# A change to a kernel

A Trainium2 kernel in raw Bass. Each change is traced through the code before it is run; then its result is given, and at the end why.

## The inputs

From the reference program:

~~~python
D_MODEL = 2048
BATCH = 1
SEQ = 256
DEPTH = 1
ATTN_WIDTH = D_MODEL // 2
ATTN_HEAD_DIM = 128
N_ATTN_HEADS = ATTN_WIDTH // ATTN_HEAD_DIM
SSM_WIDTH = D_MODEL - ATTN_WIDTH
SSM_HEAD_DIM = 64
N_SSM_HEADS = SSM_WIDTH // SSM_HEAD_DIM
N_SSM_GROUPS = 2
SSM_HEADS_PER_GROUP = N_SSM_HEADS // N_SSM_GROUPS
D_STATE = 128
SSM_CONV = 4
SSM_CHUNK = 256
SSM_CONV_CH = SSM_WIDTH + 2 * N_SSM_GROUPS * D_STATE
MOBA_BLOCK = 256
MOBA_TOPK = 3
MOBA_Q_CHUNK = 32
REL_BUCKETS = 32
REL_MAX_DIST = 128
FFN_DIM = 5632
FFN_CONV = 3
IN_COLS = 3 * ATTN_WIDTH + 2 * SSM_WIDTH + 2 * N_SSM_GROUPS * D_STATE + N_SSM_HEADS
EPS = 1e-6
GRID_W = 64
MEM_LEN = 256
NA_HEADS = 8
NA_HEAD_DIM = 128
NA_WIDTH = NA_HEADS * NA_HEAD_DIM
NA_ROWS_MAX = 8
NA_COLS = 16
MLA_HEADS = 8
MLA_Q_RANK = 512
MLA_KV_RANK = 256
MLA_NOPE_DIM = 128
MLA_ROPE_DIM = 64
MLA_V_DIM = 128
MLA_QK_DIM = MLA_NOPE_DIM + MLA_ROPE_DIM
MLA_WIDTH = MLA_HEADS * MLA_V_DIM
ROPE_THETA = 10000.0
Q_BLOCK = 128
X_HEADS = 4
def setup_inputs(seed=0):
    out = dict(first_inputs(seed))
    for name, value in second_inputs(seed + 1).items():
        if name != "x":
            out[name + "_2"] = value
    return out
def setup_inputs(seed=0):
    import zlib
    import numpy as np
    out = dict(_drawn_inputs(seed))
    spreads = {}
    factors = {'norm_mix_g': 2.761,
     'conv_ssm_b': 8.0,
     'd_skip': 4.111,
     'ssm_norm_g': 3.47,
     'norm_ffn_g': 3.278,
     'conv_ffn_b': 8.0,
     'ln_mix_2': 2.926,
     'q_norm_2': 8.0,
     'kv_norm_2': 4.916,
     'na_out_norm_2': 5.122,
     'mla_out_norm_2': 5.479,
     'ln_mem_2': 8.0,
     'mem_norm_2': 8.0,
     'ln_ffn_2': 5.037,
     'final_norm_2': 2.789}
    for name, (base, spread) in spreads.items():
        noise = np.random.default_rng([zlib.crc32(name.encode()), seed]).standard_normal(out[name].shape)
        drawn = base * np.exp(spread * noise) if base else spread * noise
        out[name] = __import__('jax').numpy.asarray(drawn.astype(out[name].dtype))
    for name, factor in factors.items():
        out[name] = (out[name] * factor).astype(out[name].dtype)
    return out
~~~

## The kernel

This version passes the check below. Parts that the changes do not touch are left out, as marked.

~~~python
from contextlib import ExitStack
import numpy as np
import concourse.bass as bass
from concourse import mybir
F32 = mybir.dt.float32
F32R = mybir.dt.float32r
I32 = mybir.dt.int32
ALU = mybir.AluOpType
ACT = mybir.ActivationFunctionType
AX_X = mybir.AxisListType.X
P = 128
D = 2048
S = 256
FF = 5632
FC = FF // P
EPS = 1e-6
MASKED = -3.0e38
TILE = 2048
HALF = TILE // 2
RAW = 4
SLOTS = 4
# ... lines 22 to 35 left out
H0 = {k: 2 * v for k, v in T0.items()}
# ... lines 37 to 39 left out
G0, _g = {}, 0
for _name, _n in GROUPS:
    G0[_name] = _g
    _g += _n
ADA_ORDER = [1, 0, 2, 4, 3, 5]
ADA_PSUM = 7
# ... lines 46 to 84 left out
def moba_at(u):
    return AL0["moba"] + u if u < 2 else AL0["moba2"] + u - 2
def tmp_before(name):
    return TMP0[name]
K0 = {"mem": 0, "mix": 4, "ffn": 8, "lnmix": 12, "qkv": 20, "lnmem": 22, "lnffn": 26}
NORM = {_n: _i + 1 for _i, _n in enumerate(["mem", "mix", "mixs", "moba", "ffn", "lnmix", "qkv", "na", "mla",
# ... lines 91 to 95 left out
           11: ["rot", H0["ukv"]], **{_i: [H0["ukv"] + _i - 11] for _i in range(12, 18)},
           18: [H0["wa2"] + 3], 19: [H0["wa2"] + 4], 20: [H0["wa2"] + 5, H0["wa2"] + 6],
           **{_i: [H0["wa2"] + _i - 14] for _i in range(21, 32)}}
def ssm_until(h):
    return H0["qkv"] + 6 + 26 * h // 16
def moba_until(i):
    if i < 8:
# ... lines 103 to 109 stand in the diff
            return n0 + (n1 - n0) * (h - a) // (b - a)
def block_program(nc, stream, ada, xT, memT, vecs, consts, onehot, relb, rpb_dram, fin_row, out, rel_small,
                  rel_dram, k_dram, v_dram):
    ctx = ExitStack()
    with ctx:
        def sb(name, shape, dt=F32):
            return ctx.enter_context(nc.sbuf_tensor(name, shape, dt))
        def sem(name):
            return ctx.enter_context(nc.semaphore(name))
        raw = sb("raw", [P, RAW, TILE])
        w_hi = sb("w_hi", [P, SLOTS, HALF], F32R)
        w_lo = sb("w_lo", [P, SLOTS, HALF], F32R)
        res = sb("res", [P, 16, S])
        a_both = sb("a_both", [P, 16, 2, S], F32R)
        a_hi, a_lo = a_both[:, :, 0, :], a_both[:, :, 1, :]
# ... lines 125 to 130 left out
        mod = sb("mod", [P, 6, 16])
        small = sb("small", [P, 64])
# ... lines 133 to 139 left out
        ada_acc = arena[:, 11264:13312]
# ... lines 141 to 151 left out
        bias = work[:, 0:1024].rearrange("p (r n) -> p r n", r=2)
# ... lines 153 to 159 left out
        ps = ctx.enter_context(nc.psum_tensor("ps", [P, 8, 512], F32))
# ... lines 161 to 166 left out
        row_a, row_b, row_c = rstd[:, 0:S], rstd[:, S:2 * S], rstd[:, 2 * S:3 * S]
# ... lines 168 to 189 left out
        def ffn_pair(p):
            return work[:, 2048 + p % 4 * 512:2560 + p % 4 * 512].rearrange("p (c t) -> p c t", t=S)
        def early(k):
            return arena[:, 10240 + k * S:10240 + (k + 1) * S]
        def ada_part(p):
            return ps[:, 4 + 2 * p:6 + 2 * p, :].rearrange("p b n -> p (b n)")
# ... lines 196 to 203 left out
        half_used = sem("half_used")
        evac = [sem("evac0"), sem("evac1")]
# ... lines 206 to 208 left out
        dve_step = sem("dve_step")
        fold_ready, dts_ready, zsq_ready = sem("fold_ready"), sem("dts_ready"), sem("zsq_ready")
        tmp_ready, ah_ready, al_ready = sem("tmp_ready"), sem("ah_ready"), sem("al_ready")
# ... lines 212 to 228 left out
            sem("seg_ready"), sem("seg_summed"), sem("decay_ready"), sem("m_ready"),
            sem("y_ready"), sem("y_done"))
        rot_ready, rot_done = sem("rot_ready"), sem("rot_done")
        out_ready, out_scaled, s_out = sem("out_ready"), sem("out_scaled"), sem("s_out")
        s_gain, rt_ready, rt_copied = sem("s_gain"), sem("rt_ready"), sem("rt_copied")
        last_y, fsq_ready, fin_ready = sem("last_y"), sem("fsq_ready"), sem("fin_ready")
        sq2_ready, sq2_done = sem("sq2_ready"), sem("sq2_done")
# ... lines 236 to 241 stand in the diff
        fg_ready, hsq_ready, gs_ready = sem("fg_ready"), sem("hsq_ready"), sem("gs_ready")
        def col(name, i=0, n=1):
            return vec[:, V0[name] + i:V0[name] + i + n]
        def const(name, a=0, b=None):
            width = dict(CONST)[name]
            return con[:, C0[name] + a:C0[name] + (width if b is None else b)]
        def acc(G):
            return ps[:, 2 * (G % 2):2 * (G % 2) + 2, :].rearrange("p b (c t) -> p (b c) t", t=S)
# ... lines 250 to 257 left out
        def ada_slot(n):
            at = ADA_AT[n] - 15360
            return arena[:, ADA_AT[n]:ADA_AT[n] + 1024] if at < 0 else work[:, 3072 + at:4096 + at]
        def head_out(u, chunks):
            if chunks == 1:
                return ps[:, 6 + u % 2:7 + u % 2, 0:S]
            return acc(u)[:, 0:chunks, :]
# ... lines 265 to 270 left out
        def _(sp):
            def stream_tile(t, first=False, i=None, step=4):
                if not first:
                    sp.wait_ge(lo_ready, 2 * t - 2 * RAW + 2 if i is None else i * 2 * step + (2 * t - 2 * RAW + 2))
                sp.dma_start(raw[:, t % RAW], stream[t if i is None else i * step + t])\
                  .then_inc(raw_landed[t % RAW], 16)
            def ada_row(n):
                if ADA_LAST[n] is not None:
                    sp.wait_ge(ada_used, ADA_LAST[n] + 1)
                if n == ADA_Z:
                    sp.wait_ge(sq2_done, 4)
                if ADA_AT[n] == 10240 and n < ADA_Q + 4:
                    sp.wait_ge(gram_ready, 2)
                if ADA_AT[n] == 15360 and n < ADA_Q + 4:
                    sp.wait_ge(al_ready, al_before("mix") + 4)
                if n == ADA_X:
                    sp.wait_ge(r_ready, NORM["mixs"])
                sp.dma_start(ada_slot(n), ada[n]).then_inc(ada_landed[ADA_SEM[n]], 16)
# ... lines 289 to 303 left out
            for t in range(4, T0["up"]):
# ... lines 305 to 309 left out
                if 14 <= t < 18:
                    q = t - 14
                    sp.dma_start(res[:, 4 * q:4 * q + 4, :], xT[:, 4 * q:4 * q + 4, :]).then_inc(s_res[q], 16)
# ... lines 313 to 321 left out
            with sp.Fori(0, 8) as g:
                for s in range(8):
                    stream_tile(101 + s, i=g, step=8)
                    if s % 2 == 0:
                        n = g * 4 + (160 + s // 2)
                        sp.wait_ge(ada_used, n - 1)
                        sp.dma_start(ada_slot(160 + s // 2 % 2), ada[n]).then_inc(ada_landed[s // 2 % 2], 16)
# ... lines 329 to 355 left out
        def _(pool):
            pool.memset(ones[:, :], 1.0).then_inc(ones_ready, 1)
            def low_part(h, i=None):
                pool.wait_ge(hi_ready, h + 1 if i is None else i * 8 + (h + 1))
                pool.tensor_tensor(w_lo[:, h % SLOTS], raw_half(h), w_hi[:, h % SLOTS].bitcast(F32),
                                   ALU.subtract).then_inc(lo_ready, 1)
# ... lines 362 to 367 left out
        def _(act):
# ... lines 369 to 380 left out
            def his(base, n, h=None):
                for i in range(n):
                    hi(h, base + i)
# ... lines 384 to 408 left out
            def exp_head(u):
                act.wait_ge(max_ready, u + 1)
                src = logit[:, u % 2, :] if u < 16 else ps[:, 4 + u % 2, :]
                for qt in range(2):
                    ins = act.activation(prob[:, u % 2, qt * S:(qt + 1) * S], src[:, qt * S:(qt + 1) * S],
                                         ACT.Exp, bias=small[:, 4 * (u % 2) + qt:4 * (u % 2) + qt + 1],
                                         scale=1.0 if u < 16 else 192 ** -0.5,
# ... lines 416 to 451 left out
            def mix_operand(q):
# ... lines 453 to 455 left out
                for j in range(4):
                    c = 4 * q + j
                    ins = act.activation(t[:, j, :], t[:, j, :], ACT.Identity, bias=mod[:, 1, c:c + 1],
                                         scale=mod[:, 0, c:c + 1])
# ... lines 460 to 528 left out
            for j in range(2):
# ... lines 530 to 533 left out
                act.activation(z_r[:, 4 * j:4 * j + 4, :], acc(G), ACT.Silu).then_inc(evac[G % 2], 1)
# ... lines 535 to 538 left out
            def qkv_out(g):
# ... lines 540 to 543 left out
                if g < 4:
                    act.copy(region(0, 16)[:, 4 * g:4 * g + 4, :], acc(G)).then_inc(evac[G % 2], 1)
# ... lines 546 to 548 left out
            def mixs_high(q):
                act.wait_ge(y_scaled, q + 1)
                act.wait_ge(half_used, hq + 46 + 2 * q)
                act.copy(a_hi[:, 8 + 4 * q:12 + 4 * q, :], z_r[:, 4 * q:4 * q + 4, :]).then_inc(ah_ready, 1)
# ... lines 553 to 604 left out
            beside(moba_until(15), H0["wa"])
# ... lines 606 to 609 left out
                    else:
                        G = G0[name] + q
                        act.wait_ge(evac[G % 2], G // 2 + 1)
                return wait
            ha, hu = H0["wa"], H0["up"]
            his(ha + 3, 1)
            for q in range(3):
# ... lines 617 to 636 stand in the diff
                act.activation(conv[:, par, 0:2, :], conv[:, par, 0:2, :], ACT.Silu).then_inc(silu_ready, 1)
            def hidden_high(name, n):
                if name == "down":
                    act.wait_ge(hid_ready, min(2 * n + 2, 22))
                elif n <= 10:
                    for G in (G0["gu"] + 2 * n, G0["gu"] + 2 * n + 1):
                        act.wait_ge(evac[G % 2], G // 2 + 1)
                act.wait_ge(half_used, H0[name] + (2 * n - 6 if n < 2 else 4 * (n - 1)))
                quad, a = n % 11, (n % 2) * 4
                act.copy(a_hi[:, a:a + 4, :], hidden[:, 4 * quad:4 * quad + 4, :]).then_inc(hs_ready, 1)
# ... lines 647 to 657 left out
            def second_sums(name, g, i=None):
                halves = H0[name] + 8 * g + 8
                act.wait_ge(half_used, halves if i is None else i * 16 + halves)
                taken = g - 1 if name == "up" else 22 + g - 3
                if taken > 0:
                    act.wait_ge(two_added, taken if i is None else i * 2 + taken)
# ... lines 664 to 679 left out
            def with_gain(name, q, gain):
                if q >= 2:
                    act.wait_ge(al_ready, al_before(name) + q - 1)
                k = tmp_before(name) + q
                gained(tmp_of(k), res[:, 4 * q:4 * q + 4, :], gain).then_inc(tmp_ready, 1)
# ... lines 685 to 723 left out
            act.wait_ge(sq2_done, K0["qkv"] + 2)
# ... lines 725 to 731 left out
            def side(i):
                if i == 2:
                    act.wait_ge(tmp_ready, t_qkv + 1)
                    act.wait_ge(half_used, hw2 + 58)
                    act.copy(a_hi[:, 8:12, :], ckv_r[:, 0:4, :]).then_inc(ah_ready, 1)
                if i == 3:
                    act.wait_ge(tmp_ready, t_qkv + 2)
                    act.wait_ge(half_used, hw2 + 59)
                    act.copy(a_hi[:, 12:14, :], ckv_r[:, 4:6, :]).then_inc(ah_ready, 1)
                if i in (14, 15):
# ... lines 742 to 746 left out
                    for t in range(2):
                        ins = act.activation(v2_r[:, t, 512 * j:512 * j + 512], acc_tok(G)[:, t, :], ACT.Copy,
                                             scale=tok(1, t))
# ... lines 750 to 793 left out
            def exp_x(u):
                act.wait_ge(max_ready, u + 1)
                for qt in range(2):
                    ins = act.activation(prob[:, u % 2, qt * S:(qt + 1) * S], ps[:, 4, qt * S:(qt + 1) * S],
                                         ACT.Exp, bias=small[:, 4 * (u % 2) + qt:4 * (u % 2) + qt + 1],
                                         scale=512 ** -0.5,
# ... lines 800 to 804 left out
            def xo_high(q, src):
                act.wait_ge(half_used, hx + 26 + 2 * q)
                act.copy(a_hi[:, 4 * q:4 * q + 4, :], src).then_inc(ah_ready, 1)
# ... lines 808 to 850 left out
            def gate_silu(par, g, i=None):
                act.wait_ge(gs_ready, g + 1 if i is None else i * 2 + (g + 1))
# ... lines 853 to 904 left out
            for q in range(2):
                for t in range(2):
                    y = res_tok(q)[:, t, :]
                    act.activation(y, y, ACT.Copy, scale=fin_y[:, t:t + 1]).then_inc(out_scaled, 1)
        @block.tensor
        def _(pe):
            def wait_half(h, i=None, step=0):
                pe.wait_ge(lo_ready, h + 1 if i is None else i * step + (h + 1))
            def half_T(h, out4, c0, first, last, chunks=4, inc=True):
                for k in range(2):
                    for f in range(chunks):
                        w = slice(k * 512 + f * P, k * 512 + (f + 1) * P)
                        o = out4[:, f, :]
                        pe.matmul(o, w_hi[:, h % SLOTS, w], a_hi[:, c0 + k, :], start=first and k == 0 and f % 2 == 0,
                                  stop=False, skip_group_check=True)
                        pe.matmul(o, w_hi[:, h % SLOTS, w], a_lo[:, c0 + k, :], start=False, stop=False,
                                  skip_group_check=True)
# ... lines 922 to 929 stand in the diff
                        pe.matmul(o, w_hi[:, h % SLOTS, w], a_both[:, c0 + k], start=first and k == 0,
                                  stop=False, skip_group_check=True)
                        mm = pe.matmul(o[:, 0, :], w_lo[:, h % SLOTS, w], a_hi[:, c0 + k, :], start=False,
                                       stop=last and k == 1, skip_group_check=True)
                mm.then_inc(half_used, 1)
            def group_two(name, g, i=None):
                G, h0 = G0[name] + g, H0[name] + 8 * g
                n = G // 2
                pe.wait_ge(evac[G % 2], n if i is None else i + n)
                for s in range(8):
                    wait_half(h0 + s, i, 16)
                    half_two(h0 + s, g, 2 * s, s == 0, s == 7)
            def half_N(h, out2, c0, first, last, width=512):
                for k in range(2):
                    for t in range(2):
                        w = slice(k * 512, k * 512 + width)
                        a = slice(t * P, (t + 1) * P)
                        pe.matmul(out2[:, t, 0:width], a_hi[:, c0 + k, a], w_hi[:, h % SLOTS, w],
                                  start=first and k == 0, stop=False, skip_group_check=True)
                        pe.matmul(out2[:, t, 0:width], a_lo[:, c0 + k, a], w_hi[:, h % SLOTS, w],
                                  start=False, stop=False, skip_group_check=True)
                        mm = pe.matmul(out2[:, t, 0:width], a_hi[:, c0 + k, a], w_lo[:, h % SLOTS, w],
                                       start=False, stop=last and k == 1, skip_group_check=True)
                mm.then_inc(half_used, 1)
            def al_quad(k):
                pe.wait_ge(al_ready, k)
            def group(kind, G, h0, al=None, i=None, chunks=4):
                n = G // 2
                pe.wait_ge(evac[G % 2], n if i is None else i + n) if (i is not None or n) else None
# ... lines 959 to 991 left out
            def ada_sum(s, bank=7, at=0):
                pe.wait_ge(fold_ready, 2 * s + 2)
                if s:
                    pe.wait_ge(mod_ready, s)
                blocks = folded[:, s % 2, :].rearrange("p (c r) -> p r c", r=4)
                for r in range(4):
                    mm = pe.matmul(ps[32 * r:32 * r + 32, bank, at:at + 16], const("fold"), blocks[:, r, :],
                                   start=True, stop=True, skip_group_check=True)
                mm.then_inc(ada_summed, 1)
            def row_sums(name, *sums_):
                pe.wait_ge(r_ready, NORM[name])
                for o, parts in sums_:
                    for k, r in enumerate(parts):
                        mm = pe.matmul(o, ones[:, :], r, start=k == 0, stop=k == len(parts) - 1,
                                       skip_group_check=True)
                mm.then_inc(r_summed, 1)
            def transposed(src, o):
                for t in range(2):
                    mm = pe.transpose(o[:, t * P:(t + 1) * P], src[:, t * P:(t + 1) * P], ident)
                mm.then_inc(tok_ps, 1)
# ... lines 1012 to 1041 left out
            for k in range(16):
# ... lines 1043 to 1045 left out
                mm = pe.matmul(o, w_lo[:, h % SLOTS, w], a_hi[:, k, :], start=False, stop=k == 15,
                               skip_group_check=True)
            mm.then_inc(half_used, 2)
            def turn_steps():
                pe.wait_ge(dt_copied, 1)
                for t in range(2):
                    mm = pe.transpose(acc_tok(G0["dt"])[:, 1, 16 * t:16 * t + 16], dt_row[:, t * P:(t + 1) * P],
# ... lines 1053 to 1071 left out
            pe.wait_ge(fold_ready, ADA_PSUM)
            for t in range(2):
                for hf in range(2):
                    for c in range(4):
                        mm = pe.transpose(ps[:, 4 + 2 * t + hf, c * P:(c + 1) * P],
                                          xs_r[:, 4 * hf + c, t * P:(t + 1) * P], ident)
                    mm.then_inc(xt_ready, 1)
# ... lines 1079 to 1081 left out
            for g in range(2):
                pe.matmul(ps[:, 4 + g, 0:S], bc_r[:, g, 0:P], bc_r[:, 2 + g, :], start=True, stop=True,
                          skip_group_check=True)
                pe.matmul(ps[:, 4 + g, S:S + P], bc_r[:, g, P:S], bc_r[:, 2 + g, P:S], start=True,
                          stop=True, skip_group_check=True).then_inc(gram_ready, 1)
            tri, after = const("tri"), const("after")
            def segment(h):
# ... lines 1089 to 1096 left out
                pe.matmul(o[:, P:S], ones[:, :], r[:, S:S + P], start=False, stop=True,
                          skip_group_check=True)
                pe.matmul(o[:, S:S + P], after, r[:, S:S + P], start=True, stop=True,
                          skip_group_check=True).then_inc(seg_summed, 1)
            def state_out(h):
# ... lines 1102 to 1111 left out
                pe.matmul(o[:, P:S], xtok(1, h * 64, 64), m[:, S:S + P], start=False, stop=True,
                          skip_group_check=True).then_inc(y_ready, 1)
# ... lines 1114 to 1128 left out
            def scores(u):
# ... lines 1130 to 1136 left out
                for qt in range(2):
                    o = ps[:, 4 + u % 2, qt * S:(qt + 1) * S]
                    a = slice(qt * P, (qt + 1) * P)
                    if u < 16:
                        mm = pe.matmul(o, q_r[:, h, a], k_r[:, h, :], start=True, stop=True, skip_group_check=True)
                    else:
                        lo = 64 * (h % 2)
                        pe.matmul(o, qn_r[:, h, a], kn_r[:, h, :], start=True, stop=False, skip_group_check=True)
                        mm = pe.matmul(o, ckv_r[lo:lo + 64, h // 2, a], ckv_r[lo:lo + 64, 6, :], start=False,
                                       stop=True, skip_group_check=True)
                mm.then_inc(s_ready, 1)
            def bank_free(u):
                if u >= 2:
                    pe.wait_ge(al_ready, moba_at(u - 2) + 1 if u < 10 else al_before("na") + u - 9)
            def turn(u):
# ... lines 1152 to 1155 left out
                for kt in range(2):
                    for qt in range(2):
                        mm = pe.transpose(ps[:, 6 + u % 2, kt * S + qt * P:kt * S + (qt + 1) * P],
                                          prob[:, u % 2, qt * S + kt * P:qt * S + (kt + 1) * P], ident)
                mm.then_inc(pt_ready, 1)
            def values(u):
# ... lines 1162 to 1167 left out
                for kt in range(2):
                    mm = pe.matmul(o, v[:, kt, h * P:(h + 1) * P], probT[:, u % 2, kt * S:(kt + 1) * S],
                                   start=kt == 0, stop=kt == 1, skip_group_check=True)
                mm.then_inc(o_ready, 1)
# ... lines 1172 to 1181 left out
                beside(moba_until(2 * u - 1), moba_until(2 * u))
                turn(u)
                beside(moba_until(2 * u), moba_until(2 * u + 1))
                if u:
                    values(u - 1)
            values(7)
            beside(moba_until(15), moba_until(15) + 3)
# ... lines 1189 to 1198 stand in the diff
                pe.matmul(ps[:, 4, 0:S], ones[:, :], early(k), start=k == 0, stop=False, skip_group_check=True)
            for p in range(2):
                if p:
                    pe.wait_ge(sq2_ready, K0["ffn"] + 4)
                else:
                    pe.wait_ge(last_sq, 1)
                for j in range(2 * p, 2 * p + 2):
# ... lines 1206 to 1216 stand in the diff
                    group_two("up", g, i)
            group_two("up", 20)
            for s in range(8):
                wait_half(H0["up"] + 168 + s)
                if s == 0:
                    G = G0["up"] + 21
                    pe.wait_ge(evac[G % 2], G // 2)
                if s == 6:
                    G = G0["up"] + 20
                    pe.wait_ge(evac[G % 2], G // 2 + 1)
                    ada_sum(5, 0)
                half_two(H0["up"] + 168 + s, 21, 2 * s, s == 0, s == 7)
            def down(name, hs0):
# ... lines 1230 to 1232 left out
                def step(half, n, i, first, last):
                    par = n % 2
                    base_n = base + 4 * n
                    pe.wait_ge(hl_ready, hs0 + n + 1 if i is None else i * 2 + (hs0 + n + 1))
                    for s in range(4):
                        cg, kp = s // 2, s % 2
                        if first and kp == 0 and half == 0:
                            pe.wait_ge(evac[sets[cg]], (G + cg) // 2)
                        if first and s == 0 and half == 0 and name == "down":
# ... lines 1242 to 1258 left out
            def win2_half(n):
# ... lines 1260 to 1266 left out
                c0 = (2 * s + 8) % 16
# ... lines 1268 to 1271 left out
            def rotate(name, G, chunks):
                pe.wait_ge(evac[G % 2], G // 2)
                for j, c in enumerate(chunks):
                    mm = pe.matmul(acc(G)[:, j, :], const("rot"), ckv_r[:, c, :], start=True, stop=True,
                                   skip_group_check=True)
                mm.then_inc(rot_ready, 1)
# ... lines 1278 to 1369 left out
            def scores_x(u):
# ... lines 1371 to 1374 left out
                for qt in range(2):
                    for c in range(4):
                        mm = pe.matmul(ps[:, 4, qt * S:(qt + 1) * S], qx_r[:, 4 * x + c, qt * P:(qt + 1) * P],
                                       kx_r[:, 4 * x + c, :], start=c == 0, stop=c == 3, skip_group_check=True)
                mm.then_inc(s_ready, 1)
            def turn_x(u):
                pe.wait_ge(p_ready, u + 1)
                pe.wait_ge(pt_copied, u)
                for kt in range(2):
                    for qt in range(2):
                        mm = pe.transpose(ps[:, 5, kt * S + qt * P:kt * S + (qt + 1) * P],
                                          prob[:, u % 2, qt * S + kt * P:qt * S + (kt + 1) * P], ident)
                mm.then_inc(pt_ready, 1)
            def values_x(u):
# ... lines 1389 to 1392 left out
                if x == 3:
                    pe.wait_ge(al_ready, al_before("xo") + 3)
                for c in range(4):
                    for kt in range(2):
                        w = slice((4 * x + c) * P, (4 * x + c + 1) * P)
                        mm = pe.matmul(x_out()[:, c, :], vx_r[:, kt, w], probT[:, u % 2, kt * S:(kt + 1) * S],
                                       start=kt == 0, stop=kt == 1, skip_group_check=True)
                mm.then_inc(o_ready, 1)
# ... lines 1401 to 1426 left out
            def turn_residual(q):
                if q >= 2:
                    pe.wait_ge(rt_copied, q - 1)
                for t in range(2):
                    for j in range(4):
                        mm = pe.transpose(turned_quad(q)[:, t, j * P:(j + 1) * P],
                                          res[:, 4 * q + j, t * P:(t + 1) * P], ident)
                mm.then_inc(rt_ready, 1)
# ... lines 1435 to 1452 left out
        def _(dve):
            linked = [0]
            def link(ins):
                linked[0] += 1
                ins.then_inc(dve_step, 1)
            def settle(extra=None):
                dve.wait_ge(dve_step, linked[0] if extra is None else extra + linked[0])
            def chunked(ap):
                return ap.rearrange("p (c t) -> p c t", t=S)
            def ada_row(n):
                hs, k, p = n // 16, n % 16, n // 16 % 2
# ... lines 1464 to 1476 stand in the diff
                    dve.wait_ge(ada_used, n + 1)
                    fold_half(hs, a)
            def fold_half(hs, sums):
                s, p = hs // 2, hs % 2
                at = 13312 if hs >= 10 else 12288 if hs == 8 else 11264
                t = arena[:, at:at + 1024]
                dve.wait_ge(fold_ready, hs) if hs else None
                link(dve.transpose(t, sums))
                settle()
                if s >= 2:
                    dve.wait_ge(ada_summed, s - 1)
                dve.tensor_reduce(folded[:, s % 2, 32 * p:32 * p + 32], t.rearrange("p (b i) -> p b i", i=32), AX_X,
                                  ALU.add).then_inc(fold_ready, 1)
            rows_done = [0]
            def ada_rows(until):
                for n in range(rows_done[0], until):
                    ada_row(n)
                rows_done[0] = max(rows_done[0], until)
            def ada_mod(s, bank=7, at=0):
                dve.wait_ge(ada_summed, s + 1)
                sl = ADA_ORDER[s]
                dve.tensor_tensor(mod[:, s, :], ps[:, bank, at:at + 16], col("b_ada", 16 * sl, 16), ALU.add)\
                   .then_inc(mod_ready, 1)
                dve.wait_ge(mod_ready, s + 1)
                if sl in (1, 4):
                    g = col("mix_g" if sl == 1 else "ffn_g", 0, 16)
                    dve.scalar_tensor_tensor(out=mod[:, s, :], in0=mod[:, s, :], scalar=1.0, in1=g,
                                             op0=ALU.add, op1=ALU.mult).then_inc(mod_scaled, 1)
                    dve.wait_ge(mod_scaled, 1 if sl == 1 else 2)
            def root(v, u, y):
                link(dve.tensor_scalar(u.bitcast(I32), v.bitcast(I32), 1, None, ALU.logical_shift_right))
                settle()
                link(dve.tensor_scalar(y.bitcast(I32), u.bitcast(I32), -1.0, float(0x5F3759DF), ALU.mult,
                                       ALU.add))
                settle()
                for _ in range(3):
                    link(dve.scalar_tensor_tensor(out=u, in0=v, scalar=-0.5, in1=y, op0=ALU.mult,
                                                  op1=ALU.mult))
                    settle()
                    link(dve.tensor_tensor(u, u, y, ALU.mult))
                    settle()
                    link(dve.scalar_tensor_tensor(out=y, in0=u, scalar=1.5, in1=y, op0=ALU.add,
                                                  op1=ALU.mult))
                    settle()
            def means(name, *sums_):
                dve.wait_ge(r_summed, NORM[name])
                for v, width in sums_:
                    link(dve.tensor_scalar(v, v, 1.0 / width, EPS, ALU.mult, ALU.add))
                settle()
            def add_up(k, dst, n=4):
                dve.wait_ge(sq2_ready, k + 1)
                dve.tensor_reduce(dst, sq2(k, n).rearrange("p c t -> p t c"), AX_X, ALU.add).then_inc(sq2_done, 1)
            def parts_ready(k):
                dve.wait_ge(sq2_done, k + 1)
                dve.engine_nop().then_inc(r_ready, 1)
            def low(name, q, at, src):
                dve.wait_ge(ah_ready, al_before(name) + q + 1)
                dve.tensor_tensor(a_lo[:, at:at + 4, :], src, a_hi[:, at:at + 4, :].bitcast(F32),
                                  ALU.subtract).then_inc(al_ready, 1)
# ... lines 1536 to 1539 left out
            def token_scaled(name, q, n):
                if q >= 2:
                    dve.wait_ge(al_ready, al_before(name) + q - 1)
                dve.tensor_tensor(tmp_of(tmp_before(name) + q), res_quad(q), over_chunks(row_a, 4), ALU.mult)\
                   .then_inc(xr_ready, 1)
            def out_rows(dst, G, row, halves, n=4):
                dve.wait_ge(half_used, halves)
                dve.tensor_tensor(dst, acc(G)[:, 0:n, :], over_chunks(row, n), ALU.mult).then_inc(evac[G % 2], 1)
# ... lines 1548 to 1582 left out
            def head_low(u, at, gain, n):
                dve.wait_ge(ah_ready, n)
                dve.scalar_tensor_tensor(out=a_lo[:, at, :], in0=ps[:, 6 + u % 2, 0:S], scalar=gain,
                                         in1=a_hi[:, at, :].bitcast(F32), op0=ALU.mult, op1=ALU.subtract)\
                   .then_inc(al_ready, 1)
            def heads_sum(n, src, dst):
                dve.wait_ge(hsq_ready, n)
                dve.tensor_reduce(dst, src.rearrange("p c t -> p t c"), AX_X, ALU.add).then_inc(r_ready, 1)
            def residual(q, src, halves, signal, gate=None):
                dve.wait_ge(half_used, halves)
                r = res[:, 4 * q:4 * q + 4, :]
                if gate is None:
                    ins = dve.tensor_tensor(r, src, r, ALU.add)
                else:
                    for j in range(4):
                        ins = dve.scalar_tensor_tensor(out=r[:, j, :], in0=src[:, j, :],
# ... lines 1599 to 1601 left out
            def hidden_low(hs0, n):
                dve.wait_ge(hs_ready, hs0 + n + 1)
                quad, a = n % 11, (n % 2) * 4
                dve.tensor_tensor(a_lo[:, a:a + 4, :], hidden[:, 4 * quad:4 * quad + 4, :],
                                  a_hi[:, a:a + 4, :].bitcast(F32), ALU.subtract).then_inc(hl_ready, 1)
# ... lines 1607 to 1616 left out
            def convolve(dst, src, w, b, taps, signal, extra=None):
                for c in range(4):
                    link(dve.tensor_scalar(dst[:, c, :], src[:, c, :], w(c, taps - 1), b(c), ALU.mult,
                                           ALU.add))
                for shift in range(1, taps):
                    settle(extra)
                    for c in range(4):
                        ins = dve.scalar_tensor_tensor(out=dst[:, c, shift:S], in0=src[:, c, 0:S - shift],
                                                       scalar=w(c, taps - 1 - shift),
                                                       in1=dst[:, c, shift:S], op0=ALU.mult, op1=ALU.add)
                        if shift < taps - 1:
                            link(ins)
                ins.then_inc(signal, 1)
            def conv_ssm(name, g, j, par):
                G = G0[name] + g
                dve.wait_ge(half_used, H0[name] + 8 * g + 8)
                if j == 2:
                    dve.wait_ge(silu_ready, 1)
                convolve(conv[:, par], acc(G), lambda c, t: col("cs_w", 4 * (4 * j + c) + t),
                         lambda c: col("cs_b", 4 * j + c), 4, evac[G % 2])
# ... lines 1637 to 1642 stand in the diff
            for q in range(4):
                low_of_ring("mem", q, 4 * q)
            add_up(0, early(0))
            add_up(1, early(1))
            ada_rows(2)
            dve.wait_ge(rel_ps, 1)
            settle()
# ... lines 1650 to 1653 left out
            ada_rows(4)
            v, u = ps[:, 7, 0:S], ps[:, 7, S:2 * S]
            means("mem", (v, D))
            root(v, u, row_c)
            dve.engine_nop().then_inc(row_ready, 1)
            def boundary(s):
                if s == 0:
                    means("mix", (ps[:, 6, 0:S], D))
                    root(ps[:, 6, 0:S], ps[:, 6, S:2 * S], row_a)
                    ada_rows(46)
                ada_mod(s)
# ... lines 1665 to 1694 left out
            hx, hb, hq, hw, ha = H0["xs"], H0["bz"], H0["qkv"], H0["wb"], H0["wa"]
# ... lines 1696 to 1703 left out
            dve.wait_ge(half_used, H0["dt"] + 2)
# ... lines 1705 to 1707 left out
            for t in range(2):
                ins = dve.tensor_tensor(dts[:, 0, 16 * t:16 * t + 16], acc_tok(G)[:, 1, 16 * t:16 * t + 16],
# ... lines 1710 to 1740 left out
            for t in range(2):
                ins = dve.scalar_tensor_tensor(out=dts[:, 11, 16 * t:16 * t + 16],
# ... lines 1743 to 1749 left out
            for g in range(2):
                dve.tensor_tensor(gram[:, g, 0:S], ps[:, 4 + g, 0:S], tri, ALU.mult)
                ins = dve.tensor_tensor(gram[:, g, S:S + P], ps[:, 4 + g, S:S + P], tri[:, 0:P], ALU.mult)
            ins.then_inc(gram_masked, 1)
            dve.wait_ge(gram_masked, 1)
            def mixing(h):
# ... lines 1756 to 1758 left out
                for t, (a, b) in enumerate([(0, S), (S, S + P)]):
                    ins = dve.scalar_tensor_tensor(out=mix_m[:, h % 2, a:b], in0=ps[:, 6 + h % 2, a:b],
# ... lines 1761 to 1783 left out
            dve.engine_nop().then_inc(r_ready, 1)
# ... lines 1785 to 1788 left out
            for c in range(8):
                g = c // 4
                ins = dve.scalar_tensor_tensor(out=z_r[:, c, :], in0=z_r[:, c, :], scalar=col("ssm_g", c),
# ... lines 1792 to 1794 left out
            def moba_low(u):
                head_low(u, u, col("attn_g", u), moba_at(u) + 1)
            def mixs_low(q):
                low("mixs", q, 8 + 4 * q, z_r[:, 4 * q:4 * q + 4, :])
            def residual_part(name, q, gate):
                G = G0[name] + q
                residual(q, acc(G), H0[name] + 4 * q + 4, evac[G % 2], gate)
            front(0)
            back(0)
            for u in range(8):
# ... lines 1805 to 1809 left out
                if u == 5:
                    residual_part("wb", 0, 2)
                if u == 7:
                    residual_part("wb", 1, 2)
                rows_to(moba_until(2 * u))
                if u == 3:
                    mixs_low(1)
# ... lines 1817 to 1824 stand in the diff
            dve.engine_nop().then_inc(row_ready, 1)
            residual_part("wb", 3, 2)
# ... lines 1827 to 1833 stand in the diff
                                                   in1=row_b, op0=ALU.mult, op1=ALU.mult)
                link(ins)
                settle()
                return dve.tensor_tensor(res_quad(q)[:, a:b, :], acc(G)[:, a:b, :], res_quad(q)[:, a:b, :], ALU.add)
            for q in range(3):
                G = G0["wa"] + q
                wa_out(q, 0, 4).then_inc(evac[G % 2], 1)
                rows_to(ha + 4 * q + 4)
                if q:
                    add_up(K0["ffn"] + q - 1, early(q - 1))
            add_up(K0["ffn"] + 2, early(2))
# ... lines 1845 to 1880 stand in the diff
                dve.tensor_tensor(o, o, low_sums(g), ALU.add).then_inc(two_added, 1)
                dve.wait_ge(two_added, n + 1 if i is None else i * 2 + (n + 1))
            def up_conv(g, i=None, extra=None):
                G = G0["up"] + g
                both_sums(g, g, i)
                if g >= 2:
                    dve.wait_ge(hid_ready, g - 1 if i is None else i * 2 + (g - 1))
                def column(name, n, k):
                    if i is None:
# ... lines 1890 to 1893 left out
            def up_gate(g, i=None):
                base = 3 + g + 1
                dve.wait_ge(silu_ready, base if i is None else i * 2 + base)
                o = hidden[:, 2 * g:2 * g + 2, :] if i is None else hidden[:, bass.ds(i * 4 + 2 * g, 2), :]
                dve.tensor_tensor(o, conv[:, g % 2, 0:2, :], conv[:, g % 2, 2:4, :], ALU.mult)\
                   .then_inc(hid_ready, 1)
            def last_slice_rows(i):
                for s in range(4):
# ... lines 1902 to 1904 left out
                    a = ada_acc[:, s % 2 * 1024:(s % 2 + 1) * 1024]
                    dve.scalar_tensor_tensor(out=a, in0=ada_slot(160 + s % 2),
                                             scalar=small[:, bass.ds(i * 2 + (16 + s // 2), 1)], in1=a,
                                             op0=ALU.mult, op1=ALU.add).then_inc(ada_used, 1)
            dve.wait_ge(fold_ready, 10)
            link(dve.memset(ada_acc, 0.0))
            hu = H0["up"]
# ... lines 1912 to 1937 left out
            def residual_row(q, src, halves, signal, count, row):
                dve.wait_ge(half_used, halves)
# ... lines 1940 to 1942 left out
                dve.tensor_tensor(res_quad(q), res_quad(q), t, ALU.add).then_inc(signal, 1)
# ... lines 1944 to 1953 left out
            def gated_out(q, halves, signal):
                dve.wait_ge(half_used, halves)
                for a in range(2):
                    if a:
                        settle()
                    for j in range(4):
                        r = res[:, 4 * q + j, :]
                        ins = dve.scalar_tensor_tensor(out=r, in0=acc_two(q)[:, j, a, :],
# ... lines 1962 to 1982 left out
            dve.tensor_tensor(row_a, row_b, row_c, ALU.mult).then_inc(row_ready, 1)
# ... lines 1984 to 1987 left out
            for q in range(4):
                ins = dve.tensor_tensor(res_quad(q), res_quad(q), over_chunks(row_c, 4), ALU.mult)
# ... lines 1990 to 2164 left out
            def token_out(q, halves, signal):
                o = acc_tok(G0["down2"] + q) if q < 2 else ps[:, 2 * q:2 * q + 2, :]
                dve.wait_ge(half_used, halves)
                for t in range(2):
                    y = res_tok(q)[:, t, :]
                    ins = dve.scalar_tensor_tensor(out=y, in0=o[:, t, :], scalar=tok(0, t), in1=y, op0=ALU.mult,
# ... lines 2171 to 2205 left out
    both = np.stack([gate.reshape(k, -1, 256), value.reshape(k, -1, 256)], axis=2)
# ... lines 2207 to 2212 left out
    after = (p[:, None] > p[None, :]).astype(np.float32)
# ... lines 2214 to 2240 left out
def _layout(a):
# ... lines 2242 to 2252 left out
    up = a["w_up"][0]
# ... lines 2254 to 2300 left out
~~~

## The check

Each version is built for the chip and then run in the instruction-level simulator with its race detector on. The run must end, and the outputs must be finite and agree with the reference within bounds. A version can fail by a data race, a semaphore race, a deadlock, NaN or inf, wrong values, a read of memory that it has not written, or a refusal by the build. The simulator fills memory that was never written with NaN and refuses most reads of bytes that still belong to an earlier tile.

## Change 1, to the kernel above

~~~diff
--- before.py
+++ after.py
@@ -103,7 +103,8 @@
         return H0["qkv"] + 40 + i + 1
     return H0["wb"] + 12 * (i - 7) // 8
 ROW_POINTS = [(-1, 0), (3, 2), (58, 64), (62, 66), (92, 98), (105, 112), (111, 112), (129, 128), (130, 128),
-              (138, 140), (146, 140), (166, 152), (182, 160), (186, 160)]
+              (138, 140), (146, 140), (164, 150), (168, 154), (176, 160), (186, 160)]
+ADA_BACK = 150
 def rows_by(h):
     for (a, n0), (b, n1) in zip(ROW_POINTS, ROW_POINTS[1:]):
         if a <= h <= b:
@@ -236,6 +237,7 @@
         r_ready, r_summed, row_ready = sem("r_ready"), sem("r_summed"), sem("row_ready")
         tok_ps, tok_ready = sem("tok_ps"), sem("tok_ready")
         last_res, last_sq = sem("last_res"), sem("last_sq")
+        wa_pair, sqrt_ready = sem("wa_pair"), sem("sqrt_ready")
         fs_ready, fh_ready, fl_ready = sem("fs_ready"), sem("fh_ready"), sem("fl_ready")
         xr_ready, mod_scaled = sem("xr_ready"), sem("mod_scaled")
         lc_ready, two_added = sem("lc_ready"), sem("two_added")
@@ -617,20 +619,23 @@
                 his(ha + 4 + 4 * q, 4)
                 residual_ready("wa")(q)
                 square2(K0["ffn"] + q, res_quad(q))
-            his(ha + 16, 4)
             k = K0["ffn"] + 3
             act.wait_ge(sq2_done, k - 1)
+            act.activation(small[:, 37:38], small[:, 36:37], ACT.Sqrt)
             for p in range(2):
                 act.wait_ge(last_res, p + 1)
                 act.activation(sq2(k)[:, 2 * p:2 * p + 2, :], res_quad(3)[:, 2 * p:2 * p + 2, :], ACT.Square)\
                    .then_inc(sq2_ready if p else last_sq, 1)
-            for p in range(8):
-                act.wait_ge(fs_ready, p + 1)
-                act.wait_ge(half_used, hu)
-                for j in range(2):
-                    c = 2 * p + j
-                    ins = act.activation(a_hi[:, c, :], ffn_pair(p)[:, j, :], ACT.Identity, bias=mod[:, 4, c:c + 1])
-                ins.then_inc(fh_ready, 1)
+                if p == 0:
+                    his(ha + 16, 4)
+            act.wait_ge(r_summed, NORM["ffn"])
+            act.activation(row_a, ps[:, 4, 0:S], ACT.Sqrt, scale=1.0 / D, bias=small[:, 36:37]).then_inc(sqrt_ready, 1)
+            for c in range(16):
+                act.wait_ge(fs_ready, c + 1)
+                if c == 0:
+                    act.wait_ge(half_used, hu)
+                act.activation(a_hi[:, c, :], ffn_pair(c // 2)[:, c % 2, :], ACT.Identity, bias=mod[:, 4, c:c + 1])\
+                   .then_inc(fh_ready, 1)
             his(hu + 4, 4)
             def ffn_silu(par, G, i=None):
                 act.wait_ge(evac[G % 2], G // 2 + 1 if i is None else i + (G // 2 + 1))
@@ -922,8 +927,10 @@
                         mm = pe.matmul(o, w_lo[:, h % SLOTS, w], a_hi[:, c0 + k, :], start=False,
                                        stop=last and k == 1, skip_group_check=True)
                 mm.then_inc(half_used, 1)
-            def half_two(h, g, c0, first, last):
+            def half_two(h, g, c0, first, last, chunks_ready=None):
                 for k in range(2):
+                    if chunks_ready is not None:
+                        pe.wait_ge(fl_ready, chunks_ready + k)
                     for f in range(4):
                         w = slice(k * 512 + f * P, k * 512 + (f + 1) * P)
                         o = acc_two(g)[:, f]
@@ -1189,10 +1196,32 @@
             pe.wait_ge(exp_done, 8)
             row_sums("moba", (ps[:, 5, 0:S], [early(0)]))
             beside(moba_until(15) + 3, H0["wa"])
-            for n in range(16):
+            for n in range(12):
                 if n < 4:
                     al_quad(moba_at(2 * n + 1) + 1)
                 half_of("T", "wa", n, 4, 0)
+            G = G0["wa"] + 3
+            pe.wait_ge(evac[G % 2], G // 2)
+            for p in range(2):
+                for s in range(4):
+                    h = H0["wa"] + 12 + s
+                    if p == 0:
+                        wait_half(h)
+                    for k in range(2):
+                        for f in range(2 * p, 2 * p + 2):
+                            w = slice(k * 512 + f * P, k * 512 + (f + 1) * P)
+                            o, c = acc(G)[:, f, :], 2 * s + k
+                            pe.matmul(o, w_hi[:, h % SLOTS, w], a_hi[:, c, :], start=c == 0 and f % 2 == 0, stop=False,
+                                      skip_group_check=True)
+                            pe.matmul(o, w_hi[:, h % SLOTS, w], a_lo[:, c, :], start=False, stop=False,
+                                      skip_group_check=True)
+                            mm = pe.matmul(o, w_lo[:, h % SLOTS, w], a_hi[:, c, :], start=False, stop=c == 7,
+                                           skip_group_check=True)
+                    if p == 1:
+                        mm.then_inc(half_used, 1)
+                if p == 0:
+                    mm.then_inc(wa_pair, 1)
+            ada_sum(4)
             pe.wait_ge(row_ready, 2)
             pe.wait_ge(r_ready, NORM["ffn"])
             for k in range(3):
@@ -1206,11 +1235,9 @@
                     mm = pe.matmul(ps[:, 4, 0:S], ones[:, :], sq2(K0["ffn"] + 3)[:, j, :], start=False, stop=j == 3,
                                    skip_group_check=True)
             mm.then_inc(r_summed, 1)
-            ada_sum(4)
             for n in range(8):
-                pe.wait_ge(fl_ready, n + 1)
                 wait_half(H0["up"] + n)
-                half_two(H0["up"] + n, 0, 2 * n, n == 0, n == 7)
+                half_two(H0["up"] + n, 0, 2 * n, n == 0, n == 7, 2 * n + 1)
             group_two("up", 1)
             with pe.Fori(0, 9) as i:
                 for g in range(2, 4):
@@ -1464,13 +1491,14 @@
                 if k == 0 and hs >= 2:
                     dve.wait_ge(fold_ready, hs - 1 if hs < ADA_PSUM else hs)
                 dve.wait_ge(ada_landed[ADA_SEM[n]], 16 * ADA_TURN[n])
-                a = ada_part(p) if hs < ADA_PSUM else ada_acc[:, p * 1024:(p + 1) * 1024]
+                old = ada_part(p) if hs < ADA_PSUM or n > ADA_BACK else ada_acc[:, p * 1024:(p + 1) * 1024]
+                a = ada_part(p) if n == ADA_BACK else old
                 ck = small[:, 16 + k:17 + k]
                 if k == 0:
                     ins = dve.tensor_scalar(a, ada_slot(n), ck, None, ALU.mult)
                 else:
                     dve.wait_ge(ada_used, n)
-                    ins = dve.scalar_tensor_tensor(out=a, in0=ada_slot(n), scalar=ck, in1=a,
+                    ins = dve.scalar_tensor_tensor(out=a, in0=ada_slot(n), scalar=ck, in1=old,
                                                    op0=ALU.mult, op1=ALU.add)
                 ins.then_inc(ada_used, 1)
                 if k == 15:
@@ -1637,6 +1665,7 @@
             G = G0["msum"]
             dve.engine_nop().then_inc(evac[G % 2], 1)
             link(dve.memset(tab_row[:, S:REL], MASKED))
+            dve.memset(small[:, 36:37], EPS)
             dve.wait_ge(s_vec, 16)
             dve.tensor_tensor(fin_ln, col("fin_g", 0, 16), col("lnmix_g", 0, 16), ALU.mult)
             dve.wait_ge(c_ready, 1)
@@ -1817,8 +1846,12 @@
                 if u:
                     moba_low(u - 1)
             moba_low(7)
+            dve.wait_ge(al_ready, moba_at(7) + 1)
+            ada_rows(151)
             heads_sum(8, q_r, early(0))
+            ada_rows(152)
             residual_part("wb", 2, 2)
+            ada_rows(154)
             v = ps[:, 5, 0:S]
             means("moba", (v, 1024))
             root(v, ps[:, 5, S:2 * S], row_b)
@@ -1827,7 +1860,10 @@
             ada_rows(156)
             def wa_out(q, a, b):
                 G = G0["wa"] + q
-                dve.wait_ge(half_used, ha + 4 * q + 4)
+                if q == 3 and a == 0:
+                    dve.wait_ge(wa_pair, 1)
+                else:
+                    dve.wait_ge(half_used, ha + 4 * q + 4)
                 for j in range(a, b):
                     o = acc(G)[:, j, :]
                     ins = dve.scalar_tensor_tensor(out=o, in0=o, scalar=mod[:, 2, 4 * q + j:4 * q + j + 1],
@@ -1845,36 +1881,40 @@
             parts_ready(10)
             G = G0["wa"] + 3
             wa_out(3, 0, 2).then_inc(last_res, 1)
-            link(wa_out(3, 2, 4))
+            ins = wa_out(3, 2, 4)
+            ins.then_inc(last_res, 1)
+            ada_mod(4)
+            dve.wait_ge(last_res, 2)
+            dve.engine_nop().then_inc(evac[G % 2], 1)
+            dve.wait_ge(r_summed, NORM["ffn"])
+            dve.engine_nop().then_inc(sq2_done, 1)
+            mean = ps[:, 4, S:2 * S]
+            link(dve.tensor_scalar(mean, ps[:, 4, 0:S], 1.0 / D, EPS, ALU.mult, ALU.add))
+            dve.wait_ge(sqrt_ready, 1)
+            link(dve.reciprocal(row_a, row_a))
             settle()
-            dve.engine_nop().then_inc(last_res, 1)
-            dve.engine_nop().then_inc(evac[G % 2], 1)
-            v = ps[:, 4, 0:S]
-            means("ffn", (v, D))
-            dve.engine_nop().then_inc(sq2_done, 1)
-            root(v, ps[:, 4, S:2 * S], row_a)
-            ada_mod(4)
-            def ffn_scaled(p):
-                for j in range(2):
-                    c = 2 * p + j
-                    ins = dve.scalar_tensor_tensor(out=ffn_pair(p)[:, j, :], in0=res[:, c, :], scalar=mod[:, 3, c:c + 1],
-                                                   in1=row_a, op0=ALU.mult, op1=ALU.mult)
-                ins.then_inc(fs_ready, 1)
-            def ffn_low(p):
-                dve.wait_ge(fh_ready, p + 1)
-                for j in range(2):
-                    c = 2 * p + j
-                    ins = dve.scalar_tensor_tensor(out=a_lo[:, c, :], in0=ffn_pair(p)[:, j, :], scalar=mod[:, 4, c:c + 1],
-                                                   in1=a_hi[:, c, :].bitcast(F32), op0=ALU.add, op1=ALU.subtract)
-                ins.then_inc(fl_ready, 1)
+            link(dve.scalar_tensor_tensor(out=row_b, in0=mean, scalar=-0.5, in1=row_a, op0=ALU.mult, op1=ALU.mult))
+            settle()
+            link(dve.tensor_tensor(row_b, row_b, row_a, ALU.mult))
+            settle()
+            link(dve.scalar_tensor_tensor(out=row_a, in0=row_b, scalar=1.5, in1=row_a, op0=ALU.add, op1=ALU.mult))
+            settle()
+            def ffn_scaled(c):
+                if c >= 8:
+                    dve.wait_ge(fl_ready, c - 7)
+                dve.scalar_tensor_tensor(out=ffn_pair(c // 2)[:, c % 2, :], in0=res[:, c, :], scalar=mod[:, 3, c:c + 1],
+                                         in1=row_a, op0=ALU.mult, op1=ALU.mult).then_inc(fs_ready, 1)
+            def ffn_low(c):
+                dve.wait_ge(fh_ready, c + 1)
+                dve.scalar_tensor_tensor(out=a_lo[:, c, :], in0=ffn_pair(c // 2)[:, c % 2, :], scalar=mod[:, 4, c:c + 1],
+                                         in1=a_hi[:, c, :].bitcast(F32), op0=ALU.add, op1=ALU.subtract)\
+                   .then_inc(fl_ready, 1)
             ffn_scaled(0)
             ffn_scaled(1)
-            for p in range(8):
-                ffn_low(p)
-                if p < 6:
-                    if p >= 2:
-                        dve.wait_ge(fl_ready, p - 1)
-                    ffn_scaled(p + 2)
+            for c in range(16):
+                ffn_low(c)
+                if c < 14:
+                    ffn_scaled(c + 2)
             def both_sums(g, n, i=None):
                 dve.wait_ge(lc_ready, n + 1 if i is None else i * 2 + (n + 1))
                 o = acc_two(g)[:, :, 0, :]
~~~

### Trace

1. Hunks in order.
- a. `ROW_POINTS` tail changes; `ADA_BACK = 150`.
- b. New semaphores `wa_pair`, `sqrt_ready`.
- c. ACT: dummy Sqrt on `small[:, 36:38]`; `his(ha + 16, 4)` moved; Sqrt from `ps[:, 4, 0:S]` into `row_a`; `fs_ready`/`fh_ready` per chunk.
- d. `half_two` gains an `fl_ready` wait per k.
- e. PE: group wa+3 split by column pair in `acc(G)`; `wa_pair`; `ada_sum(4)` (bank 7) moved earlier.
- f. PE: old `ada_sum(4)` removed; `chunks_ready = 2n + 1`.
- g. `ada_row`: rows 150 to 159 accumulate in `ada_part(p)`.
- h. DVE `memset(small[:, 36:37], EPS)`.
- i. `ada_rows(151/152/154)` around `heads_sum`.
- j. `wa_out(3, 0, 2)` waits on `wa_pair`.
- k. DVE: `ada_mod(4)` earlier; `mean` in `ps[:, 4, S:2S]`; reciprocal and one Newton step; `row_b` as scratch; per-chunk scaling.

2. Rows 150 to 159. Here n // 16 = 9, so p = 1 and `ada_part(1)` is `ps[:, 6:8, :]`, banks 6 and 7. Row 150 has `old` = `ada_acc[:, 1024:2048]` and `a` = PSUM. Rows 151 to 159 have both in PSUM. Each has one PSUM tensor input, which the Trainium skill's page "PSUM — Partial Sum Buffer" allows on VectorE. Row 150 writes all 1024 columns before any read.

Are banks 6 and 7 free? Moba heads u = 6 and 7 use `ps[:, 6 + u % 2, 0:S]`. `head_low(7)` waits `ah_ready` at `moba_at(7) + 1` and raises `al_ready`. The new `dve.wait_ge(al_ready, moba_at(7) + 1)` precedes `ada_rows(151)`. `heads_sum(8, ...)` with its `hsq_ready` wait comes after row 150; the ACT lines raising `hsq_ready` are left out.

Could `rows_to` reach row 150 earlier? `moba_until(14)` = H0["wb"] + 10. H0 and `rows_to` are left out.

3. The fold. Row 159 has k = 15 and calls `fold_half(9, a)`. The transpose reads banks 6 and 7 into `arena[:, 11264:12288]`, and `fold_ready` becomes 10. `ada_sum(4)` waits `fold_ready >= 2*4 + 2 = 10` before its `start=True` matmuls into bank 7, so it follows the last read. The DVE lines that issue rows 156 to 159 use `rows_to(ha + 4 * q + 4)`. With the new points row 160 is reached at h = 176, not 182. Those calls need at most `half_used >= ha + 12`, which PE supplies before `ada_sum(4)`, so no cycle is visible.

4. Split wa+3 group. `acc(G)` spans two banks of 512 columns with S = 256, so chunks 0 and 1 lie in the first bank and chunks 2 and 3 in the second.
- p = 0 writes only the first bank, with `start` at c = 0, f = 0.
- f = 1 finds cleared bits and overwrites.
- p = 1 starts at f = 2 in the second bank.

DVE `wa_out(3, 0, 2)` waits `wa_pair >= 1` and touches only the first bank while PE writes the second. `wa_out(3, 2, 4)` waits `half_used >= ha + 16`, reached by the four p = 1 increments. Halves ha+12 to ha+15 are four consecutive values modulo `SLOTS = 4`, so all are resident together. The release comes from p = 1 only. ACT issues halves up to ha+15 in `his(ha + 4 + 4q, 4)` with q = 2, whose slots belong to ha+8 to ha+11, released in the n < 12 loop. The group is sound.

5. Moved `his(ha + 16, 4)`. ACT runs the p = 0 square (needs `last_res` 1, from `wa_pair`), then `his`, whose slots p = 1 on PE releases, then the p = 1 square. PE's p = 1 matmuls need nothing from ACT. DVE `ada_mod(4)` waits `ada_summed >= 5`, which PE raises before waiting on `row_ready` and `r_ready`. `parts_ready(10)` precedes it on DVE. `last_res` is raised to 1 and then 2, both on DVE. No deadlock arises here.

6. `small[:, 36:37]`. It is written once by an unlinked DVE memset at the start. ACT reads it only after `sq2_done >= k - 1`, raised by much later DVE instructions beyond many `settle()` points. Whether columns 36 and 37 have other users is in lines left out; the printed users are columns 0 to 7 and 16 to 31. Bias as a [128,1] SBUF pointer is a legal operand.

7. Per-chunk counts.
- `ffn_pair(c // 2)` has four slots, eight chunks.
- c = 8 reuses the slot of c = 0 and waits `fl_ready >= 1`, which follows `fh_ready >= 1`, so both readers are done.
- c = 15 reuses that of c = 7 and waits 8.
- PE: n = 0 waits 1 and 2 for chunks 0 and 1; n = 7 waits 15 and 16.
- ACT waits `half_used >= hu` once, and later chunks follow it in the queue.

Totals of `fs_ready`, `fh_ready` and `fl_ready` rise from 8 to 16. Later waits on them, if any, are left out.

8. Root arithmetic. `row_a` = sqrt(sum/D + EPS), then its reciprocal y, then y·(1.5 − 0.5·mean·y²). That is one Newton step on an already close estimate, which is accurate. `row_b` as scratch: its last readers are the `wa_out` scalings, complete by `last_res >= 2`. The reciprocal waits `sqrt_ready`, and `settle()` covers `mean`.

9. Bank 4 after `r_summed`. PE's last matmul into `ps[:, 4, 0:S]` raises `r_summed` to NORM["ffn"]. Two engines now wait on that same value.
- ACT: `act.wait_ge(r_summed, NORM["ffn"])`, then `act.activation(row_a, ps[:, 4, 0:S], ACT.Sqrt, ...)`, a read of bank 4 on all 128 partitions.
- DVE: `dve.wait_ge(r_summed, NORM["ffn"])`, a nop raising `sq2_done`, then `dve.tensor_scalar(mean, ps[:, 4, 0:S], ...)`, which reads bank 4 columns 0 to 255 and writes `mean` to bank 4 columns 256 to 511.

Does anything order the two? `dve.wait_ge(sqrt_ready, 1)` stands after the `tensor_scalar`, not before it. ACT's neighbours are the p = 1 square, waiting `last_res >= 2`, and the `r_summed` wait; neither depends on `dve_step` or on that `sq2_done` increment. ACT's next wait, `fs_ready`, comes after the Sqrt. Both engines are idle on the same increment and start together.

The Trainium skill's page "PSUM — Partial Sum Buffer" states that any two different engines on one bank and quadrant at once collide, reads against reads and disjoint columns included, and that a colliding write is mostly dropped. In the old code only DVE touched bank 4 here (`means`, `root`). The new code has an ACT read and a DVE read and write in bank 4 with no order between them.

10. Weighing. Steps 3 to 8 close on printed lines. Step 2 leaves a possible earlier conflict on banks 6 and 7 that depends on lines left out, and it would be of the same kind. Step 9 is a missing ordering edge present on every schedule: the bytes written are disjoint from those ACT reads, but the bank is shared. The forecast is a PSUM bank conflict on bank 4 between the ACT Sqrt and the DVE `tensor_scalar`.

Verdict before the run: it fails with a data race (chance of passing: 22 in 100).

### Result

The version failed with a data race.

~~~text
PsumBankConflict: PSUM bank conflict (core 0): Activation READ(ps) and the earlier DVE WRITE(ps) both use PSUM bank 4, partitions 0-31, and nothing orders them: the earlier instruction is DVE instruction #497 and engine Activation is only synchronized with DVE instructions through #493.
Prior Instruction I-16812 : DVE TensorScalarPtr out=[dt.float32@ps_set+2304:[[4096, 128], [1, 256]]] in=[dt.float32@ps_set+2048:[[4096, 128], [1, 256]], 0.00048828125, 0.000001] op0=AluOpType.mult reverse0=False op1=AluOpType.add reverse1=False apply_transpose=False is_tensor_scalar_addr=False is_scalar_tensor_tensor=False is_tensor_tensor_scan=False negate_second_output=False  update:S[dve_step]++1
Current Instruction I-1966 : ACT Activation wait:S[r_summed]>=5 out=[dt.float32@rstd_set:[[768, 128], [1, 256]]] in=[dt.float32@ps_set+2048:[[4096, 128], [1, 256]], dt.float32@small_set+36:[[64, 128], [1, 1]], 0.00048828125, 0] func=ActivationFunctionType.Sqrt  update:S[sqrt_ready]++1
~~~

## Trying a fix

Step 9 found it: I-1966 is the ACT Sqrt reading ps+2048, I-16812 (DVE #497) the `mean` write at ps+2304, both in bank 4; ACT knows DVE only through #493. A repair can order them; waiting on `sqrt_ready` before `mean` does.

~~~diff
--- before.py
+++ after.py
@@ -1890,6 +1890,6 @@
             dve.engine_nop().then_inc(sq2_done, 1)
             mean = ps[:, 4, S:2 * S]
+            dve.wait_ge(sqrt_ready, 1)
             link(dve.tensor_scalar(mean, ps[:, 4, 0:S], 1.0 / D, EPS, ALU.mult, ALU.add))
-            dve.wait_ge(sqrt_ready, 1)
             link(dve.reciprocal(row_a, row_a))
             settle()
~~~

`sqrt_ready` rises when the Sqrt completes, so every DVE access to bank 4 follows ACT's read. The Sqrt needs only `r_summed` and earlier work, so no cycle forms, and no count changes. DVE had already passed the rows in banks 6 and 7 and `ada_mod(4)`. What remains is a hidden fault in the per-chunk scaling, the new row point before the up groups, or left-out users of the changed semaphores. A pass is likely. Chance of passing: 84 in 100.

The patched version passed the check.

The pass confirms that the missing order was the fault. The patch cures it: DVE now reads the sums and writes `mean` after ACT's read has completed. It gives up the overlap of the Sqrt with the `mean` step and keeps the rest of the change. Making ACT wait for the `tensor_scalar` would also do. The forecast's "every DVE access to bank 4" is too wide: the `gram` reads of `ps[:, 4 + g, 0:S]` come earlier. The patched version was not run on a chip.

## Why change 1 failed

The rule comes from the message and from the Trainium skill's page "PSUM — Partial Sum Buffer", which agree: two engines must not use one bank and quadrant at once, even on disjoint columns. In the kernel before the change only DVE worked on these sums once PE had finished them, through `means` and `root`.

A chip could be harmed too (not run): by that page, an overlap in time raises `PSUM_COLLISION` and colliding reads mostly return wrong data.

The trace in hindsight. The forecast was right, and step 9 decided it. One phrase there bends the page: "a colliding write is mostly dropped" omits that a write colliding only with a read landed intact. The ACT access is a read, so the harm falls on the readers. "Both engines are idle" was a guess about timing; the missing order suffices. Steps 2, 3, 6 and 7 rested on left-out lines, so step 10's "Steps 3 to 8 close on printed lines" is false for steps 3, 6 and 7. Step 2 also calls `H0` left out, but its line is printed and it is `T0` that is missing. The patched version keeps that code, so the doubts on banks 6 and 7, `small[:, 36:38]` and later `fl_ready` waits are closed for this check only.

To carry over. When a change gives a second engine a read of a PSUM result released by one semaphore value, list every instruction of both engines that touches that bank after the wait. Check that a wait stands between them; disjoint columns or two reads do not make it safe.
